# A change to a kernel

A Trainium2 kernel in Tile. Each change is traced through the code before it is run; then its result is given, and at the end why.

## The inputs

From the reference program:

~~~python
D_MODEL = 1024
BATCH = 1
SEQ = 512
DEPTH = 2
GRID_W = 64
CTX_LEN = 256
HEAD_DIM = 64
MIX_WIDTH = D_MODEL
A_HEADS = MIX_WIDTH // (2 * HEAD_DIM)
A_WIDTH = A_HEADS * HEAD_DIM
DECAY_LORA = 64
ICLR_LORA = 64
GATE_LORA = 128
B_HEADS = MIX_WIDTH // (2 * HEAD_DIM)
B_KV_HEADS = 2
WINDOW = 128
BLOCK = 128
C_HEADS = MIX_WIDTH // (2 * HEAD_DIM)
NA_KH = 8
NA_KW = 16
NA_QC = 16
NA_KC = 32
D_HEADS = MIX_WIDTH // (2 * HEAD_DIM)
D_KV_HEADS = 2
D_FF = 4 * D_MODEL
ROPE_BASE = 10000.0
NORM_EPS = 1e-6
GN_EPS = 64e-5
NEG_INF = -1e30
ATTN_SCALE = HEAD_DIM ** -0.5
N_EVEN = (DEPTH + 1) // 2
N_ODD = DEPTH // 2
A_IN = 3 * A_WIDTH + 2 * DECAY_LORA + 2 * ICLR_LORA + GATE_LORA
B_IN = (B_HEADS + 2 * B_KV_HEADS) * HEAD_DIM
C_IN = 3 * C_HEADS * HEAD_DIM
D_IN = (D_HEADS + 2 * D_KV_HEADS) * HEAD_DIM
EVEN_IN = A_IN + B_IN
ODD_IN = C_IN + D_IN
kernel_name = "hybrid_rwkv7_window_natten_gqa_diffusion_trunk"
~~~

The reference program's inputs, by name, type and shape:

~~~text
x: float32 [1, 512, 1024]
c: float32 [1, 1024]
ctx: float32 [1, 256, 1024]
c_ctx: float32 [1024]
w_ada: float32 [2, 1024, 6144]
b_ada: float32 [2, 6144]
g_pre_mix: float32 [2, 1024]
g_post_mix: float32 [2, 1024]
g_pre_ff: float32 [2, 1024]
g_post_ff: float32 [2, 1024]
w_in_even: float32 [1, 1024, 2688]
w_in_odd: float32 [1, 1024, 2304]
w_out: float32 [2, 1024, 1024]
w_ff1: float32 [2, 1024, 4096]
w_ff2: float32 [2, 4096, 1024]
a_mu_prev: float32 [1, 1920]
a_mu_next: float32 [1, 1920]
a_w0: float32 [1, 2, 512]
a_w2: float32 [1, 2, 64, 512]
a_a0: float32 [1, 2, 512]
a_a2: float32 [1, 2, 64, 512]
a_g2: float32 [1, 128, 512]
a_k_k: float32 [1, 512]
a_k_a: float32 [1, 512]
a_r_k: float32 [1, 8, 64]
a_gn_w: float32 [1, 512]
a_gn_b: float32 [1, 512]
b_sink: float32 [1, 8]
c_rpb: float32 [1, 8, 15, 31]
d_q_gain: float32 [1, 64]
d_k_gain: float32 [1, 64]
~~~

## The kernel

This version passes the check below. Parts that the changes do not touch are left out, as marked.

~~~python
import math
from contextlib import ExitStack, contextmanager
import numpy as np
import concourse.bass as bass
import concourse.tile as tile
from concourse import bass_utils, mybir
from concourse._compat import with_exitstack
F32 = mybir.dt.float32
F32R = mybir.dt.float32r
AF = mybir.ActivationFunctionType
ALU = mybir.AluOpType
AX = mybir.AxisListType
PSUM = bass.MemoryType.PSUM
DRAM = bass.MemoryType.DRAM
D = 1024
KT = 8
L = 512
CTX = 256
T = L + CTX
# ... lines 20 to 26 stand in the diff
QS = 21
C0 = 6
ORDERED = {mybir.EngineType.PE, mybir.EngineType.Activation, mybir.EngineType.DVE, mybir.EngineType.SP}
NP = 8
NCH = 12
FWD = [8, 9, 10, 11] + list(range(8))
BWD = [11, 10, 9, 8] + list(range(7, -1, -1))
VEC = {}
_n = 0
for _name, _w in [("c", 8), ("cc", 8), ("bada0", 48), ("bada1", 48), ("gpm", 16), ("gqm", 16), ("gpf", 16), ("gqf", 16),
                  ("mup", 15), ("mun", 15), ("w0", 8), ("a0", 8), ("kk", 4), ("ka", 4), ("rk", 4), ("gnw", 4),
                  ("gnb", 4), ("qg", 1), ("kg", 1), ("sink", 8)]:
    VEC[_name] = slice(_n, _n + _w)
    _n += _w
# ... lines 41 to 47 stand in the diff
NCON = _n
def constants():
    con = np.zeros((128, NCON), np.float32)
    p = np.arange(128)
    con[:, CON["ident"]] = np.eye(128)
    blk = (p[:, None] // 64 == p[None, :] // 64).astype(np.float32)
    con[:, CON["bones"]] = blk
    con[:, CON["cent"]] = np.eye(128) - blk / 64.0
    con[:, CON["ones"]] = 1.0
# ... lines 57 to 65 stand in the diff
    col = (tok % 64).astype(np.float32)[None] * inv[:, None]
    ang = np.concatenate([row, col, row, col], 0)
    sgn = np.concatenate([-np.ones(32), np.ones(32)]).astype(np.float32)[:, None]
    rot = np.stack([np.tile(np.cos(ang), (2, 1)), np.tile(np.sin(ang) * sgn, (2, 1))], 1).astype(np.float32)
    j = np.arange(128)[None]
    q = p[:, None]
    con[:, CON["tri"]] = np.concatenate([np.where(j >= q, 0.0, NEG), np.where(j <= q, 0.0, NEG)], 1)
    con[:, CON["mhalf"]] = -0.5
    con[:, CON["sel"]] = (p[:, None] // 32 == np.arange(8)[None] // 2) & (p[:, None] % 32 == np.arange(8)[None] % 2)
    nm = np.zeros((128, 3, 256), np.float32)
    for i, m in enumerate((0, 1, 3)):
# ... lines 77 to 80 left out
    return con, nm, rot
# ... lines 82 to 85 left out
ROT = np.concatenate([np.arange(16), 32 + np.arange(16), 16 + np.arange(16), 48 + np.arange(16)])
E_ROT = [1920 + 128 * j for j in range(4)] + [2432]
O_ROT = [2048] + [1536 + 128 * j for j in range(4)]
def layout(i):
# ... lines 90 to 92 left out
    def mt(w, cols, rot=()):
        w = w.reshape(KT, 128, -1)
        r2 = np.concatenate([ROT, 64 + ROT])
# ... lines 96 to 121 left out
    con, nm, rot = constants()
    return {
# ... lines 124 to 136 left out
        "con": con,
# ... lines 138 to 140 left out
NAMES = ["xT", "cT", "vec", "wada", "we", "wo_in", "wout", "wf1", "wf2", "lw2", "la2", "lg2", "rpb", "con", "nm", "rot"]
@with_exitstack
def trunk(ctx: ExitStack, tc: tile.TileContext, xT, cT, vec_d, wada, we, wo_in, wout, wf1, wf2, lw2_d, la2_d, lg2_d,
          rpb_d, con_d, nm_d, rot_d, out):
    nc = tc.nc
    V, S, G, PE = nc.vector, nc.scalar, nc.gpsimd, nc.tensor
    tt, ts, stt = V.tensor_tensor, V.tensor_scalar, V.scalar_tensor_tensor
    def act(o, i, f=AF.Copy, **k):
        return S.activation(o, i, f, **k)
    def pool(name, bufs=1, **k):
        return tc.tile_pool(name=name, bufs=bufs, reuse_waits="tile", **k)
    cp = ctx.enter_context(pool("cp"))
    sp = ctx.enter_context(pool("sp", 4))
    dp = ctx.enter_context(pool("dp", space=DRAM))
    con = cp.tile([128, CON["tri"].start], F32, name="con")
    nc.sync.dma_start(con, con_d[:, :CON["tri"].start])
    vec = cp.tile([128, NVEC], F32, name="vec")
    nc.sync.dma_start(vec, vec_d)
    C = {k: con[:, s] for k, s in CON.items() if k != "tri"}
    VV = {k: vec[:, s] for k, s in VEC.items()}
    ident = C["ident"]
    PS = [None, None, None]
    @contextmanager
# ... lines 164 to 173 stand in the diff
    def aux():
        return PS[2].tile([128, 512], F32, name="ax")
    def split(o_hi, o_lo, x, eng=V):
        act(o_hi, x)
        eng.tensor_tensor(o_lo, x, o_hi.bitcast(F32), op=ALU.subtract)
    class Stream:
        def __init__(self, wp, srcs, raws, n, cols=None):
            self.wp, self.srcs, self.raws, self.n = wp, srcs, raws, n
            self.raw, self.got, self.taken = [], [], 0
        def load(self):
            while len(self.raw) < len(self.srcs) and len(self.raw) < len(self.got) + self.raws:
# ... lines 185 to 187 left out
                self.raw.append(t)
        def ahead(self, n, more=True, eng=V):
            while len(self.got) < min(len(self.srcs), self.taken + n):
# ... lines 191 to 196 left out
                self.got.append((hi, lo))
            if more:
                self.load()
        def take(self):
            if len(self.got) == self.taken:
                self.ahead(1)
# ... lines 203 to 206 left out
    def pow_mhalf(dst, src, n):
        G.tensor_tensor(dst, src, C["mhalf"][:, :n], op=ALU.pow)
    def rstd_bcast(acc, n, res):
# ... lines 210 to 219 left out
        pb = aux()
# ... lines 221 to 224 left out
    def square_sum(pl, h, sq, nb=1):
# ... lines 226 to 238 left out
    def residual(pl, l, sub, c, o, acc, h, store, nxt=None):
        n = h.shape[2]
        res = []
# ... lines 242 to 260 left out
    ts(th, th, 0.5, 0.5, op0=ALU.mult, op1=ALU.add)
    tt(si.rearrange("p k c -> p c k")[:, 0:2], th.rearrange("p (c k) -> p c k", c=2), cc.rearrange("p (c k) -> p c k", c=2), op=ALU.mult)
    mod = cp.tile([128, 2, 48, 2], F32, name="mod")
    def ada(wa, n, mk, which, eng):
        todo = [wada[l, q, kp] for l, q in which for kp in range(4)]
        got = []
        def load():
            if todo:
                w = wa.tile([128, 2, 512], F32, name="w_raw")
                eng.dma_start(w, todo.pop(0))
                got.append(w)
        for _ in range(n - 1):
            load()
        yield
        for l, q in which:
            ps = mk()
            for kp in range(4):
                w = got.pop(0)
                for k in range(2):
                    for j in range(4):
                        PE.matmul(ps[32 * j:32 * j + 32, 0:128], si[:, 2 * kp + k, :], w[:, k, j * 128:(j + 1) * 128],
                                  start=kp + k == 0, stop=kp == 3 and k == 1)
                yield
                load()
            rows = sp.tile([128, 128], F32, name="adar", bufs=2)
            act(rows, ps[:, 0:128])
            yield
            pt = ps[:, 256:264]
            PE.matmul(pt, rows, C["sel"], start=True, stop=True)
            bb = VV[f"bada{l}"][:, 4 * q:4 * q + 4]
            tt(mod[:, l, 4 * q:4 * q + 4, :], pt.rearrange("p (a b) -> p a b", b=2),
               bb.unsqueeze(2).to_broadcast([128, 4, 2]), op=ALU.add)
# ... lines 293 to 307 left out
    scr = dp.tile([21, 128, T], F32, name="scr")
# ... lines 309 to 316 left out
    def heads_rstd(pl, x, n, ops, out, name="t0", bufs=2, **k):
# ... lines 318 to 330 left out
        pb = wide()
# ... lines 332 to 334 left out
    def head_norm(pl, x, gain, n):
        pb = []
        yield from heads_rstd(pl, x[:, :n], n, lambda o, i: ts(o, i, 1.0 / 64, 1e-6, op0=ALU.mult, op1=ALU.add), pb)
        stt(x[:, :n], x[:, :n], gain, pb[0][:, :n], op0=ALU.mult, op1=ALU.mult)
    def product(w, uh, ul, a, b, step=8):
# ... lines 340 to 347 left out
    def columns(W, ms, uh, ul, done, parts=lambda m: ((0, L), (L, T))):
# ... lines 349 to 383 left out
    def vtok(pl, vfm, nt=6):
        v = pl.tile([128, nt, 128], F32, name="v")
        pt = wide()
# ... lines 387 to 402 left out
    def soft_t(P, n, PT, mk):
        h = (n + 1) // 2 if n > 4 else n
        for k0, k1 in ((0, h), (h, n)):
            if k1 > k0:
                pt = mk()
# ... lines 408 to 461 left out
    def units(us, n):
# ... lines 463 to 471 left out
        for u in range(len(us)):
            g, nxt = (us[u + 1] if u + 1 < len(us) else None), None
            for it in items:
                yield it
                for _ in range(n):
                    if g is not None:
                        try:
                            next(g)
                        except StopIteration as e:
                            g, nxt = None, e.value
            while g is not None:
# ... lines 483 to 485 left out
                except StopIteration as e:
                    g, nxt = None, e.value
            items = nxt
    def units_b(bt):
        env = {}
        def unit(jp):
            if jp == 0:
                env["rot"] = rot_table(bt)
                env["tri"] = bt.tile([128, 256], F32, name="tri")
# ... lines 495 to 520 left out
            def stacks():
# ... lines 522 to 526 left out
                return qs, bt.tile([128, T], F32, name="om")
            held = []
            for blk in range(6):
# ... lines 530 to 533 left out
                st = 512 - nl * 128
# ... lines 535 to 554 left out
    def units_d(dt, scr, out):
        env = {}
# ... lines 557 to 608 left out
    def units_c(ct, nm, need, begun, mk, out):
        def unit(pr):
            bias = []
            for h in range(2):
                hd = 2 * pr + h
                bs = ct.tile([128, 3, 256], F32, name=f"bias{h}", bufs=2)
# ... lines 615 to 636 left out
            pt = wide()
# ... lines 638 to 641 left out
            pt = mk()
# ... lines 643 to 651 left out
            for m in range(4):
                s0 = min(max(16 * m - 8, 0), 32)
# ... lines 654 to 673 left out
    c3 = lambda a: a.rearrange("p (c t) -> p c t", t=64)
    def mix_setup(rc):
# ... lines 676 to 680 left out
        G.memset(scan, 1.0)
        G.memset(scan[:, 0::64], 0.0)
        w0h = rc.tile([128, 16], F32, name="w0h")
        ts(w0h, vec[:, VEC["w0"].start:VEC["a0"].stop], 0.5, None, op0=ALU.mult)
        kkh = rc.tile([128, 4], F32, name="kkh")
        ts(kkh, VV["kk"], 0.5, None, op0=ALU.mult)
        kah = rc.tile([128, 4], F32, name="kah")
        ts(kah, VV["ka"], 0.5, None, op0=ALU.mult)
        oka = rc.tile([128, 4], F32, name="oka")
        ts(oka, VV["ka"], -0.5, 1.0, op0=ALU.mult, op1=ALU.add)
        ldc = rc.tile([128, 1], F32, name="ldc")
        V.memset(ldc, -0.5 * EM05)
        E = [rc.tile([128, NCH, 66], F32, name=f"E{d}") for d in range(2)]
        for e in E:
            G.memset(e[:, :, 0:1], 1.0)
            G.memset(e[:, :, 65:66], 1.0)
        wl = rc.tile([128, T], F32, name="wl")
        al = rc.tile([128, T], F32, name="al")
        return dict(lw2=lw2, la2=la2, scan=scan, w0h=w0h, kkh=kkh, kah=kah, oka=oka, ldc=ldc, E=E, wl=wl, al=al)
    def mix_lora(R):
        for j, a in enumerate((R["wl"], R["al"])):
            nc.sync.dma_start(a, scr[j])
        act(R["wl"], R["wl"], AF.Tanh)
    def mix_gate(ct):
        lg2 = ct.tile([128, 512], F32, name="lg2")
        nc.sync.dma_start(lg2, lg2_d)
        gl = ct.tile([128, T], F32, name="gl")
        nc.sync.dma_start(gl, scr[2])
# ... lines 709 to 715 stand in the diff
        r = rt.tile([128, T], F32, name="r")
        k = rt.tile([128, T], F32, name="k")
        nc.sync.dma_start(k, scr[3 + 3 * p + 1])
        nc.sync.dma_start(r, scr[3 + 3 * p])
        yield
        yield
        pb = []
        yield from heads_rstd(rt, k, T, lambda o, i: ts(o, i, 1e-24, None, op0=ALU.max), pb, "t", NT0, scale=VV["kk"][:, p:p + 1])
        kk = rt.tile([128, T], F32, name="kk")
        stt(kk, k, R["kkh"][:, p:p + 1], pb[0][:, :T], op0=ALU.mult, op1=ALU.mult)
        yield
        E, EI, IC = R["E"], [], []
        for d in range(2):
            ds = slice(d * 64, d * 64 + 64)
            def lora(wt, src, bias, o):
                ps = wide()
                for a, b in ((0, L), (L, T)):
                    PE.matmul(ps[:, a:b], wt[ds, p * 128:(p + 1) * 128], src[ds, a:b], start=True, stop=True)
# ... lines 734 to 744 left out
            IC.append(lora(R["la2"], R["al"], R["w0h"][:, 8 + d * 4 + p:8 + d * 4 + p + 1], rt.tile([128, T], F32, name=f"ic{d}")))
            yield
            act(E[d][:, :, 1:65], c3(cum), AF.Exp)
            act(cum, cum, AF.Exp, scale=-1.0)
            EI.append(cum)
            yield
        yield FRONT
# ... lines 752 to 782 stand in the diff
                nc.sync.dma_start(nscr[p, i0:i0 + 24].rearrange("i s t -> s i t"), xv[o:o + 32, :, 32 * b:32 * b + 32])
        N = iv.tile([128, 32, 32], F32, name="N")
        nc.sync.dma_start(N[0:96], nscr[p])
        X = iv.tile([128, 32, 32], F32, name="X")
# ... lines 787 to 793 stand in the diff
            a, b = s + 1, 31 - s
            pr = iv.tile([128, 256], F32, name="pr")
            tv = pr[0:96, 0:a * b].rearrange("p (i t) -> p i t", t=b)
            tt(tv, X[0:96, 0:a, s:s + 1].to_broadcast([96, a, b]), N[0:96, s:s + 1, s + 1:32].to_broadcast([96, a, b]), op=ALU.mult)
            tt(X[0:96, 0:a, s + 1:32], X[0:96, 0:a, s + 1:32], tv, op=ALU.add)
            if s % 2:
                yield QUIET if s > QS else None
        V.tensor_copy(N[0:96].rearrange("p s i -> p i s"), X[0:96])
        nc.sync.dma_start(xscr[p], X[0:96])
        nc.sync.dma_start(tscr[p], N[0:96])
        w1 = rt.tile([128, T], F32, name="xw")
        for d in range(2):
            for b in range(2):
                o = d * 64 + b * 32
                i0 = d * 48 + b * 24
                nc.sync.dma_start(xv[o:o + 32, :, 32 * b:32 * b + 32], xscr[p, i0:i0 + 24].rearrange("i s t -> s i t"))
# ... lines 810 to 832 stand in the diff
            for i in range(12):
                for o in (0, 64):
                    PE.matmul(pw[o + 32:o + 64, i * 32:i * 32 + 32], xv[o:o + 32, 12 * q + i, 32:64], w1[o:o + 32, (12 * q + i) * 32:(12 * q + i) * 32 + 32], start=True, stop=True)
            for o in (0, 64):
                act(w1[o + 32:o + 64, q * 384:q * 384 + 384], pw[o + 32:o + 64, 0:384])
            yield
        for q in range(2):
# ... lines 840 to 977 stand in the diff
        ts(n12, n12, 1.0 / 64, 64e-5, op0=ALU.mult, op1=ALU.add)
# ... lines 979 to 1004 stand in the diff
        tt(dst, pb[:, :T], v, op=ALU.mult)
        yield
        pg = wide()
        for a, b in ((0, L), (L, T)):
            PE.matmul(pg[:, a:b], gate[0][:, p * 128:(p + 1) * 128], gate[1][:, a:b], start=True, stop=True)
        g = ct.tile([128, T], F32, name="g")
        act(g, pg[:, :T])
        p3w["gate"] = g
        yield
    def mix_last(p, y, ct, dst, g, mk):
        sq = ct.tile([128, T], F32, name="t", bufs=2)
        n12 = sp.tile([128, 12], F32, name="n12")
        r12 = sp.tile([128, 12], F32, name="r12")
        act(sq, y.rearrange("p c f -> p (c f)"), AF.Square)
        V.tensor_reduce(n12, sq.rearrange("p (c f) -> p c f", f=64), axis=AX.X, op=ALU.add)
        ts(n12, n12, 1.0 / 64, 64e-5, op0=ALU.mult, op1=ALU.add)
        pow_mhalf(r12, n12, 12)
        for a, b in ((0, 256), (256, T)):
            c0, c1 = a // 128, b // 128
            yv = y[:, c0:c1].rearrange("p c (h f) -> p (c h) f", h=2)
            tt(yv, yv, r12[:, 2 * c0:2 * c1].unsqueeze(2).to_broadcast([128, 2 * (c1 - c0), 64]), op=ALU.mult)
            pt = mk()
            for j in range(c0, c1):
                PE.transpose(pt[:, (j - c0) * 128:(j - c0 + 1) * 128], y[:, j, :], ident)
            stt(dst[:, a:b], pt[:, :b - a], VV["gnw"][:, p:p + 1], dst[:, a:b], op0=ALU.mult, op1=ALU.add)
            stt(dst[:, a:b], dst[:, a:b], VV["gnb"][:, p:p + 1], g[:, a:b], op0=ALU.add, op1=ALU.mult)
            yield
    def drain(*gs, fill=lambda: None):
        gs = list(gs)
        while gs:
            for g in list(gs):
                if next(g, gs) is gs:
                    gs.remove(g)
            fill()
    mixs = [ExitStack() for _ in range(4)]
    res = {}
    p3w = {}
    preps = {}
    sts = [mixs[0].enter_context(pool("st0")), None]
    def until(g, mark):
        for t in g:
            if t == mark:
                return
            yield t
# ... lines 1049 to 1053 left out
    def first():
# ... lines 1055 to 1058 left out
    with psum(2, 2), pool("pat", 2, space=PSUM) as pat, pool("wp", side="right") as wp, pool("ub", 1, side="right") as ub:
        uh, ul = utiles(ub)
        ms = [19, 20, 15, 16, 17, 18] + list(range(15))
        W = Stream(wp, [we[m] for m in ms], 2, 3)
        PS[2] = pat
# ... lines 1064 to 1073 left out
        def normalise(h, n, rs):
            pb = aux()
# ... lines 1076 to 1088 left out
        def scaled(ip, h, c, a, b):
# ... lines 1090 to 1093 left out
            for k0 in (0, 4):
                v = value(k0)
                for k in range(k0, k0 + 4):
                    act(uh[k][:, a:b], v)
                    nxt = value(k + 1) if k < k0 + 3 else None
# ... lines 1099 to 1103 left out
        with tc.manual_schedule(engines=ORDERED):
# ... lines 1105 to 1127 left out
            sc = scaled(ip, hl, 0, 0, L)
# ... lines 1129 to 1133 left out
            pair = wide()
# ... lines 1135 to 1175 left out
        R = mix_setup(mixs[1].enter_context(pool("rc")))
        btx = ExitStack()
        with pool("po", 1, side="right") as pp:
            bt = btx.enter_context(pool("bt", 1, side="right"))
            cur = {}
            def done(m, a, b, ps):
# ... lines 1182 to 1190 left out
                if b == T:
                    nc.scalar.dma_start(scr[m], o)
            for n, m in enumerate(ms[:3]):
                done(m, 0, L, first_ps[n])
            for n, m in enumerate(ms[:3]):
                ps = one()
                some(ps, ws[n], L, T, 0, KT)
                W.ahead(min(n + 1, 2))
                done(m, L, T, ps)
            cg = columns(W, ms[3:], uh, ul, done)
            for _ in range(C0):
                next(cg)
            mk = lambda: pat.tile([128, 512], F32, name="ax")
            ab = attend(bt, units(units_b(bt), 1), mk, 5)
            n, due = 24, 0.0
            while next(cg, "end") != "end":
                n += 1
                due += RATE1 if ab else RATE2
                while due >= 1:
                    due -= 1
                    if ab and next(ab, "end") == "end":
                        ab = None
                        btx.close()
                        rt, iv = (mixs[q].enter_context(pool(("rt", "iv")[q - 2])) for q in (2, 3))
                    if ab is None and n > 6 * 12 + 3:
                        if early is None:
                            mix_lora(R)
                            early = first()
                        next(early, None)
            if ab:
                drain(ab)
                btx.close()
                rt, iv = (mixs[q].enter_context(pool(("rt", "iv")[q - 2])) for q in (2, 3))
            if early is None:
                mix_lora(R)
                early = first()
    p3w.update(x=ctx.enter_context(ExitStack()), m=ctx.enter_context(ExitStack()))
# ... lines 1228 to 1264 stand in the diff
                    for x in mixs[::-1]:
                        x.close()
                    p3w["W"] = ffstream(p3w["x"].enter_context(pool("wp3")), 0)
                    m0 = p3w["m0"] = p3w["m"].enter_context(pool("m0"))
                    p3w["last"] = m0.tile([128, T], F32, name="last")
                    yield from bonus(3, tl, res, gate, p3w["last"])
                    mh = m0.tile([128, KT, 256], F32R, name="mh")
                    ml = m0.tile([128, KT, 256], F32R, name="ml")
                    p3w["mh"] = mh, ml
                    for j in range(8):
                        for _ in range(3):
                            yield
                        p3w["W"].ahead(j + 1)
                        if j in (5, 6):
                            a, b = ((4, 8), (0, 3))[j - 5]
                            if a:
                                mr = m0.tile([128, 4, 256], F32, name="mr")
                            else:
                                mr = tl.tile([128, T], F32, name="t", bufs=2).rearrange("p (k t) -> p k t", k=3)
                            nc.sync.dma_start(mr, mixd[a:b, :, 0:256].rearrange("k p t -> p k t"))
                            split(mh[:, a:b], ml[:, a:b], mr)
            bg = behind()
            due = [0.0, 0.0]
            t = None
# ... lines 1289 to 1311 stand in the diff
            pass
    for l in range(2):
        for sub in range(2):
            for w in ("pre", "post"):
                if (l, sub, w) != (0, 0, "pre"):
                    mods(l, sub, w)
    GROUPS = [(0, slice(0, 256)), (0, slice(256, 512)), (1, slice(512, 768))]
    pend = []
    def tick():
        if pend and next(pend[0], pend) is pend:
            pend.pop(0)
    def flush():
        while pend:
            tick()
    def out_ff(l, W, ub, nxt, om=None):
# ... lines 1327 to 1330 left out
        def matmuls(o, pairs):
            step = 12 if o.shape[-1] <= 256 else 6
            for n, (a, b) in enumerate(pairs):
                PE.matmul(o, a, b, start=n == 0, stop=n == len(pairs) - 1)
                if n % step == step - 1:
                    tick()
        own = ExitStack()
        oa = None
        def down(m, tok, fs, f2, first=False):
            ps = one()[:, 0:tok.stop - tok.start]
            matmuls(ps, three(lambda k: f2[k][0][:, m, :], lambda k: f2[k][1][:, m, :],
                              lambda k: fs[k][0][:, tok], lambda k: fs[k][1][:, tok], 4))
            if first:
# ... lines 1344 to 1346 left out
        with pool("op", 1, side="right") as op:
            mx = ExitStack()
            mp = mx.enter_context(pool("mp", 1, side="right"))
            def mixed(gi):
                if not l and gi == 0:
                    return p3w["mh"]
                own = mp if l or gi == 1 else p3w["m0"]
                mh = own.tile([128, KT, 256], F32R, name="mh", bufs=1 + l)
                ml = own.tile([128, KT, 256], F32R, name="ml", bufs=1 + l)
                for k in (4, 0):
                    n = 4
                    if om is None:
                        n = 4 if k else 3
                        mr = p3w["m0"].tile([128, 4, 256], F32, name="mr")[:, :n]
                        nc.sync.dma_start(mr, mixd[k:k + n, :, groups[gi][1]].rearrange("k p t -> p k t"))
                    else:
                        mr = om[:, k:k + 4, groups[gi][1]]
# ... lines 1364 to 1403 left out
            def up(fs, j, tok):
# ... lines 1405 to 1481 left out
    with ExitStack() as p3:
        W = p3w["W"]
# ... lines 1484 to 1517 left out
    with ExitStack() as p5:
        atx, dtx, colx, pss = (p5.enter_context(ExitStack()) for _ in range(4))
        om1 = p5.enter_context(pool("om1")).tile([128, KT, L], F32, name="om")
        at = atx.enter_context(pool("at", 1))
# ... lines 1522 to 1529 left out
        def done4(m, a, b, ps):
# ... lines 1531 to 1536 left out
            elif m < 14:
                if a == 0:
                    c["w"] = at.tile([128, 4, 8, 32], F32, name="vw", bufs=2)
                    pr_ = ps.rearrange("p (r c) -> p r c", c=64)
                    for i in range(4):
                        s0 = min(max(16 * i - 8, 0), 32)
# ... lines 1543 to 1556 left out
        def step():
            nonlocal W5
            if cgs and 4 - len(cgs) < begun + 2 and next(cgs[0], "end") == "end":
                cgs.pop(0)
                if not cgs:
                    colx.close()
                    ubx.close()
                    wp5 = p5.enter_context(pool("wp5", side="right"))
                    W5 = ffstream(wp5, 1)
        for _ in range(6):
# ... lines 1567 to 1582 left out
        for _ in attend(at, items(), aux, 6):
# ... lines 1584 to 1594 left out
        for _ in out_ff(1, W5, ub, None, om1):
            pass
def kernel(**inputs):
# ... lines 1598 to 1601 left out
    for name in NAMES:
        a = np.ascontiguousarray(arrs[name])
        arrays[f"in_{name}_dram"] = a
        args.append(nc.dram_tensor(f"in_{name}_dram", a.shape, mybir.dt.from_np(a.dtype), kind="ExternalInput").ap())
# ... lines 1606 to 1611 left out
~~~

## The check

Each version is built for the chip and then run in the instruction-level simulator with its race detector on. The run must end, and the outputs must be finite and agree with the reference within bounds. A version can fail by a data race, a semaphore race, a deadlock, NaN or inf, wrong values, a read of memory that it has not written, or a refusal by the build. The simulator fills memory that was never written with NaN and refuses most reads of bytes that still belong to an earlier tile. Tile gives a tile its slot at its first write; tiles of one tag take their slots in the order in which the code first writes them, while other ready work may be reordered; a deadlock over slots is found when the kernel is built.

## Change 1, to the kernel above

~~~diff
--- before.py
+++ after.py
@@ -20,7 +20,7 @@
 NFF = 32
 NEG = -1.0e30
 EM05 = math.exp(-0.5)
-RATE1, RATE2, RATE3, RATE4 = 2.0, 1.5, 1.8, 1.2
+RATE1, RATE2, RATE3, RATE4, RATE5 = 2.0, 1.5, 1.8, 0.7, 0.5
 QUIET = "quiet"
 FRONT = "front"
 MERGE = "merge"
@@ -41,7 +41,7 @@
 NVEC = _n
 CON = {}
 _n = 0
-for _name, _w in [("ident", 128), ("bones", 128), ("cent", 128), ("ones", 1), ("bo2", 2), ("mab", 64), ("mg", 256),
+for _name, _w in [("ident", 128), ("bones", 128), ("cent", 128), ("ones", 1), ("bo2", 2), ("mab", 64), ("mr", 384),
                   ("mhalf", 12), ("sel", 8), ("tri", 256)]:
     CON[_name] = slice(_n, _n + _w)
     _n += _w
@@ -57,9 +57,8 @@
     con[:, CON["bo2"]] = (p[:, None] // 64 == np.arange(2)[None]).astype(np.float32)
     s = p[:, None] % 64
     t = np.arange(64)[None]
-    up = p[:, None] >= 64
     con[:, CON["mab"]] = s < t
-    con[:, CON["mg"]] = np.concatenate([(s < t) & up, s <= t, (s < t) & ~up, s + t <= 63], 1)
+    con[:, CON["mr"]] = np.concatenate([np.tile(s <= t, (1, 3)), np.tile(s + t <= 63, (1, 3))], 1)
     inv = (np.float32(10000.0) ** (-np.arange(16, dtype=np.float32) / np.float32(16))).astype(np.float32)
     tok = np.arange(L)
     row = (tok // 64).astype(np.float32)[None] * inv[:, None]
@@ -164,10 +163,13 @@
     def psum(n1, n2, n3=0):
         with ExitStack() as es:
             for q, n in enumerate((n1, n2, n3)):
+                PS[q] = PS[q] if q == 2 else None
                 if n:
                     PS[q] = es.enter_context(pool(f"ps{q}", n, space=PSUM))
             yield
     def one():
+        if PS[0] is None:
+            return wide()[:, 0:512]
         return PS[0].tile([128, 512], F32, name="x1")
     def wide():
         return PS[1].tile([128, 1024], F32, name="b2")
@@ -709,7 +711,6 @@
         act(gl, gl, AF.Tanh, scale=0.5)
         ts(gl, gl, 0.5, 0.5, op0=ALU.mult, op1=ALU.add)
         return lg2, gl
-    merged = {}
     def prep(p, R, rt, iv, sts, res, between):
         def tmp():
             return rt.tile([128, T], F32, name="t", bufs=NT0)
@@ -752,31 +753,33 @@
         st = sts[p % 2]
         XI = st.tile([128, NCH, 2, 64], F32, name="XI")
         xv = XI.rearrange("p c h t -> p (c h) t")
-        wc = st.tile([128, 2, NCH], F32, name="wc")
-        AR = [st.tile([128, NCH, 128], F32, name=f"ar{d}") for d in range(2)]
+        wc = st.tile([128, 2, NCH + 1], F32, name="wc")
+        AR = st.tile([128, NCH, 4, 64], F32, name="ar")
         BK = [st.tile([128, NCH, 128], F32, name=f"bk{d}") for d in range(2)]
         side = lambda d: (slice(0, 64), slice(64, 128))[::1 - 2 * d]
         rev = lambda a, d: a[:, :, ::-1] if d else a
+        PARTS = (((slice(0, 4), slice(8, 12)), (slice(4, 12), slice(0, 8))), ((slice(None, None, -1), slice(0, 12)),))
         for d in range(2):
-            ar, bk = AR[d], BK[d]
-            bs = side(d)[0]
-            ds = slice(d * 64, d * 64 + 64)
-            stt(rev(ar[:, :, 0:64], d), c3(kk), -2.0, E[d][:, :, 2 * d:2 * d + 64], op0=ALU.mult, op1=ALU.mult)
+            bk = BK[d]
+            for st_, ch in PARTS[d]:
+                stt(rev(AR[:, st_, d], d), c3(kk)[:, ch], -2.0, E[d][:, ch, 2 * d:2 * d + 64], op0=ALU.mult, op1=ALU.mult)
             yield
             be = tmp()
             stt(be, IC[d], 1.0, kk, op0=ALU.add, op1=ALU.mult)
             yield
-            tt(rev(bk[:, :, bs], d), c3(be), c3(EI[d]), op=ALU.mult)
-            yield
-            for c0 in (0, 4, 8):
-                pg = wide().rearrange("p (h c t) -> p h c t", h=2, t=64)
-                for c in range(4):
+            tt(rev(bk[:, :, side(d)[0]], d), c3(be), c3(EI[d]), op=ALU.mult)
+            yield
+        for s0 in (0, 4, 8):
+            pg = wide().rearrange("p (h c t) -> p h c t", h=2, t=64)
+            for c in range(4):
+                for d in range(2):
                     for h in range(2):
                         hs = slice(h * 64, h * 64 + 64)
-                        PE.matmul(pg[ds, h, c, :], bk[hs, c0 + c, bs], ar[hs, c0 + c, 0:64], start=True, stop=True)
-                tt(XI[ds, c0:c0 + 4].rearrange("p c h t -> p h c t"), pg[ds, :, 0:4],
-                   C["mab"][ds].unsqueeze(1).unsqueeze(1).to_broadcast([64, 2, 4, 64]), op=ALU.mult)
-                yield QUIET if d else None
+                        PE.matmul(pg[d * 64:d * 64 + 64, h, c, :], BK[d][hs, (FWD, BWD)[d][s0 + c], side(d)[0]], AR[hs, s0 + c, d, :], start=True, stop=True)
+            tt(XI[:, s0:s0 + 4].rearrange("p c h t -> p h c t"), pg[:, :, 0:4],
+               C["mab"].unsqueeze(1).unsqueeze(1).to_broadcast([128, 2, 4, 64]), op=ALU.mult)
+            yield
+        for d in range(2):
             for b in range(2):
                 o = d * 64 + b * 32
                 i0 = d * 48 + b * 24
@@ -787,7 +790,8 @@
         G.memset(X[0:96], 0.0)
         G.memset(X[0:96].rearrange("p a b -> p (a b)")[:, 0::33], 1.0)
         for d in range(2):
-            act(wc[:, d, :], E[d][:, :, 1 if d else 64])
+            for st_, ch in PARTS[d]:
+                act(wc[:, d, 1:][:, st_], E[d][:, ch, 1 if d else 64])
             act(IC[d], IC[d], AF.Identity, scale=R["kah"][:, p:p + 1], bias=R["oka"][:, p:p + 1])
             yield QUIET
         for s in range(31):
@@ -810,23 +814,19 @@
             nc.sync.dma_start(w1[d * 64:d * 64 + 32].rearrange("s (i t) -> s i t", t=32), tscr[p, d * 48:d * 48 + 24].rearrange("i s t -> s i t"))
         for _ in between():
             yield QUIET
-        v = st.tile([128, T], F32, name="v")
-        nc.sync.dma_start(v, scr[3 + 3 * p + 2])
-        vr = st.tile([128, T], F32, name="vr")
         kds = st.tile([128, T], F32, name="kds")
         for d in range(2):
-            ar, bk = AR[d], BK[d]
             kd = tmp() if d else kds
-            tt(kd, IC[d], k, op=ALU.mult)
+            G.tensor_tensor(kd, IC[d], k, op=ALU.mult)
             yield QUIET
-            tt(rev(bk[:, :, side(d)[1]], d), c3(kd), c3(EI[d]), op=ALU.mult)
+            tt(rev(BK[d][:, :, side(d)[1]], d), c3(kd), c3(EI[d]), op=ALU.mult)
             yield QUIET
-            tt(ar[:, :, 64:128], c3(r), E[d][:, :, 1:65], op=ALU.mult)
+            for st_, ch in PARTS[d]:
+                tt(AR[:, st_, 2 + d], c3(r)[:, ch], E[d][:, ch, 1:65], op=ALU.mult)
             yield QUIET
-        act(c3(vr)[:, :, ::-1], c3(v))
-        tt(kds, kds, kd, op=ALU.add)
+        G.tensor_tensor(kds, kds, kd, op=ALU.add)
         stt(kds, kds, VV["rk"][:, p:p + 1], r, op0=ALU.mult, op1=ALU.mult)
-        res[p] = (AR, BK, XI, v, vr, wc, kds)
+        res[p] = (AR, BK, XI, wc, kds)
         yield MERGE
         for q in range(2):
             pw = one()
@@ -840,138 +840,181 @@
             pw = one()
             for i in range(12):
                 for o in (0, 64):
-                    merged[p] = PE.matmul(pw[o:o + 32, i * 32:i * 32 + 32], w1[o + 32:o + 64, (12 * q + i) * 32:(12 * q + i) * 32 + 32], xv[o + 32:o + 64, 12 * q + i, 32:64], start=True, stop=True)
+                    PE.matmul(pw[o:o + 32, i * 32:i * 32 + 32], w1[o + 32:o + 64, (12 * q + i) * 32:(12 * q + i) * 32 + 32], xv[o + 32:o + 64, 12 * q + i, 32:64], start=True, stop=True)
             for o in (0, 64):
                 act(xv[o:o + 32, 12 * q:12 * q + 12, 32:64], pw[o:o + 32, 0:384].rearrange("p (i t) -> p i t", t=32))
             yield
-    def mix_state(sc):
-        SS = [sc.tile([128, 2, 128], F32, name=f"S{i}") for i in range(2)]
-        ZZ = [sc.tile([128, 2, 2, 2, 64], F32, name=f"Z{i}") for i in range(2)]
-        BD = sc.tile([128, 2, 2, 2, 128], F32, name="bd")
-        for b in SS + ZZ + [BD]:
-            G.memset(b, 0.0)
-        return SS, ZZ, BD
-    def chunks(p, y, ct, pch, bufs, res):
-        SS, ZZ, BD = bufs
-        AR, BK, XI, v, vr, wc, kds = res[p]
-        nxt = {}
-        def pair(ii):
-            return ((FWD[2 * ii], FWD[2 * ii + 1]), (BWD[2 * ii], BWD[2 * ii + 1]))
-        def pre_d(ii):
-            for d, (c, e) in enumerate(pair(ii)):
+    NB = 3
+    def chunks(p, y, ct, pch, res):
+        AR, BK, XI, wc, kds = res[p]
+        half = lambda q: slice(q * 64, q * 64 + 64)
+        HD = [(h, d) for h in range(2) for d in range(2)]
+        ch = (FWD, BWD)
+        v = ct.tile([128, T], F32, name="v")
+        nc.sync.dma_start(v, scr[3 + 3 * p + 2])
+        py = pch.tile([128, 2, 512], F32, name="py")
+        pd = pch.tile([128, 128], F32, name="pd")
+        yp = py[:, :, 0:384].rearrange("p h (c f) -> p h c f", f=64)
+        B = [{} for _ in range(NCH // NB)]
+        last = None
+        env = {}
+        def chain(*a, **k):
+            nonlocal last
+            if last is None:
+                last = PE.matmul(*a, **k)
+            else:
+                with tc.issue_after(last.ins):
+                    last = PE.matmul(*a, **k)
+        def factors(b):
+            pt = wide()[:, 0:NB * 256].rearrange("p (x h k) -> p h x k", x=2 * NB, h=2)
+            BT = B[b]["BT"] = ct.tile([128, 2, 2 * NB, 128], F32, name="BT", bufs=2)
+            for d in range(2):
+                for i in range(NB):
+                    PE.transpose(pt[:, :, d * NB + i], BK[d][:, ch[d][NB * b + i], :], ident)
+            act(BT[:, :, :, 0:64], pt)
+            XA = B[b]["XA"] = ct.tile([128, NB, 2, 128], F32, name="XA", bufs=2)
+            pw = wide()
+            pt = pw[:, 0:NB * 128].rearrange("p (i h k) -> p i h k", i=NB, h=2)
+            for i in range(NB):
+                PE.transpose(pt[:, i], AR[:, NB * b + i, 0:2].rearrange("p d t -> p (d t)"), ident)
+            pv = pw[:, 512:512 + NB * 128].rearrange("p (i f) -> p i f", i=NB)
+            vr = ct.tile([128, NB, 64], F32, name="vr", bufs=2)
+            c0 = BWD[NB * b + NB - 1]
+            act(vr[:, ::-1, ::-1], c3(v)[:, c0:c0 + NB])
+            for i in range(NB):
+                for d in range(2):
+                    c = FWD[NB * b + i]
+                    PE.matmul(pv[half(1 - d), i], vr[:, i] if d else v[:, c * 64:c * 64 + 64], C["cent"], start=True, stop=True)
+            act(XA[:, :, :, 64:128], pt)
+            Z = B[b]["Z"] = ct.tile([128, NB, 2, 2, 64], F32, name="Z", bufs=2)
+            for d in range(2):
+                act(Z[half(1 - d), :, d].rearrange("p i h v -> p i (h v)"), pv[half(1 - d)])
+        def masked(b):
+            AK = B[b]["AK"] = ct.tile([128, 2, NB, 64], F32, name="AK")
+            pa = wide().rearrange("p (h x) -> p h x", h=2)[:, :, 0:NB * 64].rearrange("p h (i t) -> p h i t", i=NB)
+            for i in range(NB):
+                for h, d in HD:
+                    PE.matmul(pa[half(1 - d), h, i], BK[d][half(h), ch[d][NB * b + i], half(1 - d)], AR[half(h), NB * b + i, d], start=True, stop=True)
+            tt(AK, pa, C["mab"].unsqueeze(1).unsqueeze(1).to_broadcast([128, 2, NB, 64]), op=ALU.mult)
+            pr = wide().rearrange("p (h x) -> p h x", h=2)[:, :, 0:NB * 128].rearrange("p h (x t) -> p h x t", t=64)
+            for d in range(2):
+                for i in range(NB):
+                    for j in range(2):
+                        for h in range(2):
+                            PE.matmul(pr[half(j), h, d * NB + i], BK[d][half(h), ch[d][NB * b + i], half(j)], AR[half(h), NB * b + i, 2 + d], start=True, stop=True)
+            tt(B[b]["BT"][:, :, :, 64:128], pr, C["mr"].rearrange("p (x t) -> p x t", t=64).unsqueeze(1).to_broadcast([128, 2, 2 * NB, 64]), op=ALU.mult)
+        def own(b):
+            AK, Z, XA = (B[b][x] for x in ("AK", "Z", "XA"))
+            px = wide()[:, 0:NB * 128].rearrange("p (i h v) -> p i h v", i=NB, h=2)
+            for i in range(NB):
+                for h, d in HD:
+                    PE.matmul(px[half(d), i, h], AK[half(1 - d), h, i], Z[half(1 - d), i, d, h], start=True, stop=True)
+            act(XA[:, :, :, 0:64], px)
+        def solved(b):
+            Z, XA = B[b]["Z"], B[b]["XA"]
+            pu = wide()[:, 0:NB * 256].rearrange("p (i h x) -> p i h x", i=NB, h=2)
+            for i in range(NB):
+                for h, d in HD:
+                    PE.matmul(pu[half(d), i, h], XI[half(d), NB * b + i, h], XA[half(d), i, h], start=True, stop=True)
+            act(XA[:, :, :, 64:128], pu[:, :, :, 64:128])
+            for d in range(2):
+                act(Z[half(d), :, d], pu[half(d), :, :, 0:64])
+        def local(b):
+            BT, Z = B[b]["BT"], B[b]["Z"]
+            pn = wide()[:, 0:NB * 128].rearrange("p (i d v) -> p i d v", i=NB, d=2)
+            for i in range(NB):
+                for d in range(2):
+                    for h in range(2):
+                        PE.matmul(pn[half(h), i, d], BT[:, h, d * NB + i, 0:64], Z[:, i, d, h], start=True, stop=True)
+            N = B[b]["N"] = ct.tile([128, NB, 2, 64], F32, name="Nb", bufs=2)
+            act(N, pn)
+            for i in range(NB):
                 for h in range(2):
-                    hs = slice(h * 64, h * 64 + 64)
-                    a = AR[d][hs, c:c + 2, :] if d == 0 else AR[d][hs, e:e + 2, :][:, ::-1, :]
-                    act(BD[hs, :, d, h, :], a)
-        def pre_g(i):
-            pg = one().rearrange("p (d h t) -> p d h t", d=2, h=2)
-            for d, c in enumerate((FWD[i], BWD[i])):
-                PE.matmul(pg[:, d].rearrange("p h t -> p (h t)"), BK[d][:, c, :], BD[:, i % 2, d].rearrange("p h t -> p (h t)"), start=True, stop=True)
-            Gs = ct.tile([128, 2, 2, 128], F32, name="Gs", bufs=4)
-            tt(Gs, pg, C["mg"].rearrange("p (d t) -> p d t", d=2).unsqueeze(2).to_broadcast([128, 2, 2, 128]), op=ALU.mult)
-            nxt["G", i] = Gs
-        def pre_t(ii):
-            pt = one().rearrange("p (s d t) -> p s d t", s=2, d=2)
-            for d, cc_ in enumerate(pair(ii)):
-                for s in range(2):
-                    PE.transpose(pt[:, s, d, :], BK[d][:, cc_[s], :], ident)
-            bt = ct.tile([128, 2, 2, 128], F32, name="bt", bufs=2)
-            act(bt, pt)
-            nxt["t", ii] = bt
-        def pre_v(ii):
-            Zt = ZZ[ii % 2]
-            pv = one()[:, 0:256].rearrange("p (s f) -> p s f", s=2)
-            for s in range(2):
-                for d, vv in ((0, v), (1, vr)):
-                    o = 64 - d * 64
-                    c = pair(ii)[d][s]
-                    PE.matmul(pv[o:o + 64, s, :], vv[:, c * 64:c * 64 + 64], C["cent"], start=True, stop=True)
+                    for d in range(2):
+                        c = ch[d][NB * b + i]
+                        first = not b and not i
+                        o, x, y_ = yp[half(c % 2), h, c // 2], BT[:, h, d * NB + i, 64:128], Z[:, i, d, h]
+                        if first:
+                            env["y"] = PE.matmul(o, x, y_, start=True, stop=False)
+                        else:
+                            with tc.issue_after(env["y"].ins):
+                                PE.matmul(o, x, y_, start=False, stop=False)
+        def passed(b):
+            BT, XA = B[b]["BT"], B[b]["XA"]
+            i0 = 0 if b else 1
+            pm = wide().rearrange("p (d x) -> p d x", d=2)[:, :, 0:NB * 128].rearrange("p d (i k) -> p d i k", i=NB)
+            for i in range(i0, NB):
+                s = NB * b + i
+                for d in (1, 0):
+                    for q in range(2):
+                        for h in range(2):
+                            chain(pm[half(h), d, i, half(q)], ident[half(h), half(h)],
+                                  AR[half(h), s, 2 + d] if q else ident[half(h), half(h)], start=not q, stop=False)
+                for d in (1, 0):
+                    for h in range(2):
+                        chain(pm[half(h), d, i], XA[half(d), i, h, 64:128], BT[half(d), h, d * NB + i], start=False, stop=True)
+            MQ = B[b]["MQ"] = ct.tile([128, 2, NB, 128], F32, name="MQ", bufs=2)
+            tt(MQ[:, :, i0:], pm[:, :, i0:], wc[:, :, NB * b + i0:NB * b + NB].unsqueeze(3).to_broadcast([128, 2, NB - i0, 128]), op=ALU.mult)
+        X = None
+        def step(b, i):
+            nonlocal X
+            s = NB * b + i
+            N = B[b]["N"][:, i]
+            if not s:
+                X = N
+                return
+            MQ, St = B[b]["MQ"], X
+            if s < NCH - 1:
+                for d in range(2):
+                    for h in range(2):
+                        PE.matmul(pd[half(h), half(d)], MQ[half(h), d, i, 0:64], St[half(h), d], start=True, stop=True)
+                X = ct.tile([128, 2, 64], F32, name="x", bufs=2)
+                tt(X, pd.rearrange("p (d v) -> p d v", d=2), N, op=ALU.add)
             for d in range(2):
-                o = 64 - d * 64
-                act(Zt[o:o + 64, :, d].rearrange("p s h v -> p s (h v)"), pv[o:o + 64])
-        pre_d(0)
-        pre_g(0)
-        yield
-        pre_g(1)
-        pre_d(1)
-        pre_t(0)
-        yield
-        pre_v(0)
-        yield "begin"
-        St = None
-        chb = None
-        for i in range(NCH):
-            ii, s = divmod(i, 2)
-            Gs, bt = nxt["G", i], nxt["t", ii]
-            cd = (FWD[i], BWD[i])
-            Zt = ZZ[ii % 2][:, s]
-            cha = pch.tile([128, 512], F32, name="cha", bufs=2)
-            chb = pch.tile([128, 512], F32, name="chb")
-            pr, py, pu, pd = cha[:, 0:128], cha[:, 128:256], chb[:, 0:128], chb[:, 128:384]
-            for h in range(2):
-                for d in range(2):
-                    PE.matmul(pr[d * 64:d * 64 + 64, h * 64:h * 64 + 64], Gs[:, d, h, 0:64], Zt[:, d, h, :], start=h == 0, stop=not i and h == 1)
-            if i:
-                for d in range(2):
-                    PE.matmul(pr[d * 64:d * 64 + 64, 0:128], AR[d][:, cd[d], 0:64], St[:, d, :], start=False, stop=True)
-            rr = ct.tile([128, 128], F32, name="rr")
-            act(rr, pr)
-            if i + 2 < NCH:
-                pre_g(i + 2)
-                if s == 1 and ii + 2 < 6:
-                    pre_d(ii + 2)
-            yield
-            for h in range(2):
-                for d in range(2):
-                    ds = slice(d * 64, d * 64 + 64)
-                    PE.matmul(pu[ds, h * 64:h * 64 + 64], XI[ds, cd[d], h, :], rr[ds, h * 64:h * 64 + 64], start=True, stop=True)
-            act(Zt[0:64, 0].rearrange("p h v -> p (h v)"), pu[0:64, 0:128])
-            act(Zt[64:128, 1].rearrange("p h v -> p (h v)"), pu[64:128, 0:128])
-            if i:
-                for d in range(2):
-                    PE.matmul(py[d * 64:d * 64 + 64, 0:128], AR[d][:, cd[d], 64:128], St[:, d, :], start=True, stop=False)
-            if ii < 5:
-                (pre_t, pre_v)[s](ii + 1)
-            yield
-            if i < NCH - 1:
-                Sn = SS[i % 2]
-                for d in range(2):
-                    PE.matmul(pd[:, d * 128:d * 128 + 128], bt[:, s, d, :], Zt[:, d].rearrange("p h v -> p (h v)"), start=True, stop=True)
-                for d in range(2):
-                    w = wc[:, d, cd[d]:cd[d] + 1]
-                    if i:
-                        sw = ct.tile([128, 128], F32, name="sw", bufs=2)
-                        G.tensor_scalar(sw, St[:, d, :], w, None, op0=ALU.mult)
-                    for h in range(2):
-                        hs = slice(h * 64, h * 64 + 64)
-                        q = slice(d * 128 + h * 64, d * 128 + h * 64 + 64)
-                        if i:
-                            stt(Sn[hs, d, hs], pd[hs, q], w[hs], sw[hs, hs], op0=ALU.mult, op1=ALU.add)
-                        else:
-                            ts(Sn[hs, d, hs], pd[hs, q], w[hs], None, op0=ALU.mult)
-                St = Sn
-            for h in range(2):
-                for d in range(2):
-                    PE.matmul(py[d * 64:d * 64 + 64, h * 64:h * 64 + 64], Gs[:, d, h, 64:128], Zt[:, d, h, :], start=not i, stop=not i or h == 1)
-            for d in range(2):
-                c = cd[d]
-                first = FWD.index(c) < BWD.index(c) if d == 0 else BWD.index(c) < FWD.index(c)
-                ys = y[c % 2 * 64:c % 2 * 64 + 64, c // 2, :]
-                if first:
-                    act(ys, py[d * 64:d * 64 + 64])
-                else:
-                    tt(ys, py[d * 64:d * 64 + 64], ys, op=ALU.add)
-            yield
+                c = ch[d][s]
+                for h in range(2):
+                    with tc.issue_after(env["y"].ins):
+                        PE.matmul(yp[half(c % 2), h, c // 2], MQ[half(h), d, i, 64:128], St[half(h), d], start=False, stop=True)
+        nb = NCH // NB
+        for b in range(nb + 1):
+            if b < nb:
+                factors(b)
+                yield
+            if b:
+                local(b - 1)
+                yield
+            if b < nb:
+                masked(b)
+                yield
+            if b:
+                passed(b - 1)
+                yield
+            if b < nb:
+                own(b)
+                yield
+            if b:
+                step(b - 1, 0)
+                yield
+            if b < nb:
+                solved(b)
+                yield
+            if b:
+                for i in range(1, NB):
+                    step(b - 1, i)
+                    yield
+        act(y.rearrange("p c (h f) -> p h c f", h=2), yp)
+        yield
     def mix_out(p, y, gate, ct, res):
-        v, kds = res[p][3], res[p][6]
+        kds = res[p][4]
+        v = ct.tile([128, T], F32, name="t", bufs=2)
+        nc.sync.dma_start(v, scr[3 + 3 * p + 2])
         yv = y.rearrange("p c (h f) -> p (c h) f", h=2)
         yf = y.rearrange("p c f -> p (c f)")
         sq = ct.tile([128, T], F32, name="t", bufs=2)
         act(sq, yf, AF.Square)
         pb = wide()
-        with tc.issue_after(merged[p + 1].ins):
-            for a, b in ((0, L), (L, T)):
-                PE.matmul(pb[:, a:b], C["bones"], kds[:, a:b], start=True, stop=True)
+        for a, b in ((0, L), (L, T)):
+            PE.matmul(pb[:, a:b], C["bones"], kds[:, a:b], start=True, stop=True)
         yield
         n12 = sp.tile([128, 12], F32, name="n12")
         V.tensor_reduce(n12, sq.rearrange("p (c f) -> p c f", f=64), axis=AX.X, op=ALU.add)
@@ -979,26 +1022,26 @@
         r12 = sp.tile([128, 12], F32, name="r12")
         pow_mhalf(r12, n12, 12)
         yield
-        bv = ct.tile([128, T], F32, name="t", bufs=2)
+        bv = v
         tt(bv, pb[:, :T], v, op=ALU.mult)
         yield
         tt(yv, yv, r12.unsqueeze(2).to_broadcast([128, 12, 64]), op=ALU.mult)
         yield
         pt = wide()
-        with tc.issue_after(merged[p + 1].ins):
-            for j in range(6):
-                PE.transpose(pt[:, j * 128:(j + 1) * 128], y[:, j, :], ident)
+        for j in range(6):
+            PE.transpose(pt[:, j * 128:(j + 1) * 128], y[:, j, :], ident)
         stt(bv, pt[:, :T], VV["gnw"][:, p:p + 1], bv, op0=ALU.mult, op1=ALU.add)
         yield
         pg = wide()
-        with tc.issue_after(merged[p + 1].ins):
-            for a, b in ((0, L), (L, T)):
-                PE.matmul(pg[:, a:b], gate[0][:, p * 128:(p + 1) * 128], gate[1][:, a:b], start=True, stop=True)
+        for a, b in ((0, L), (L, T)):
+            PE.matmul(pg[:, a:b], gate[0][:, p * 128:(p + 1) * 128], gate[1][:, a:b], start=True, stop=True)
         stt(bv, bv, VV["gnb"][:, p:p + 1], pg[:, :T], op0=ALU.add, op1=ALU.mult)
         nc.scalar.dma_start(mixd[p], bv)
         yield
     def bonus(p, ct, res, gate, dst):
-        v, kds = res[p][3], res[p][6]
+        kds = res[p][4]
+        v = ct.tile([128, T], F32, name="t", bufs=2)
+        nc.sync.dma_start(v, scr[3 + 3 * p + 2])
         pb = wide()
         for a, b in ((0, L), (L, T)):
             PE.matmul(pb[:, a:b], C["bones"], kds[:, a:b], start=True, stop=True)
@@ -1228,37 +1271,28 @@
     with ExitStack() as p2:
         def side(name, n=1):
             return p2.enter_context(pool(name, n, side="right"))
-        sts[1], mx, ct, tl, wa = side("st1"), side("mx"), side("ct"), side("tl"), side("wa", 4)
-        bufs = mix_state(mx)
-        p2.enter_context(psum(2, 1))
+        sts[1], ct, tl, wa = side("st1"), side("ct"), side("tl"), side("wa", 3)
+        p2.enter_context(psum(0, 2))
         pch = p2.enter_context(pool("pch", 1, space=PSUM))
         pad = p2.enter_context(pool("pad", 1, space=PSUM))
         mk = lambda: pad.tile([128, 512], F32, name="ad")
-        ag = ada(wa, 4, mk, [(0, q) for q in range(4, 12)] + [(1, q) for q in range(12)], nc.sync)
-        ys = [tl.tile([128, 6, 128], F32, name=f"y{j}") for j in range(2)]
+        ag = ada(wa, 3, mk, [(0, q) for q in range(4, 12)] + [(1, q) for q in range(12)], nc.sync)
+        y = tl.tile([128, 6, 128], F32, name="y")
         for t in early:
             if t != QUIET:
                 next(ag, None)
         gate = mix_gate(tl)
-        go_ = chunks(0, ys[0], ct, pch, bufs, res)
-        for _ in until(go_, "begin"):
-            pass
-        for _ in preps[0]:
-            pass
+        for t in preps[0]:
+            next(ag, None)
         for p in range(4):
-            cg, ahead, n = go_, [], 0
+            cg, n = chunks(p, y, ct, pch, res), 0
             def behind():
                 def out():
-                    return mix_out(p - 1, ys[(p - 1) % 2], gate, tl, res) if p else ()
+                    return mix_out(p - 1, y, gate, tl, res) if p else ()
                 if p < 3:
                     between[0] = out
                     yield from until(preps[p + 1], MERGE)
                     yield from front(p + 2)
-                    g = chunks(p + 1, ys[(p + 1) % 2], ct, pch, bufs, res)
-                    ahead.append(g)
-                    while n < 3 * NCH - 3:
-                        yield QUIET
-                    yield from until(g, "begin")
                     yield from preps[p + 1]
                 else:
                     yield from out()
@@ -1289,23 +1323,21 @@
             for _ in cg:
                 n += 1
                 due[0] += RATE3
+                due[1] += RATE4
                 while due[0] >= 1:
                     due[0] -= 1
-                    t = next(bg, None)
-                if t != QUIET:
-                    due[1] += RATE4
+                    next(bg, None)
                 while due[1] >= 1:
                     due[1] -= 1
                     next(ag, None)
-            n = 3 * NCH
             for t in bg:
-                if t != QUIET:
+                due[1] += RATE5
+                while due[1] >= 1:
+                    due[1] -= 1
                     next(ag, None)
-            if p < 3:
-                go_ = ahead[0]
         for _ in ag:
             pass
-        end = mix_last(3, ys[1], tl, p3w["last"], p3w["gate"], mk)
+        end = mix_last(3, y, tl, p3w["last"], p3w["gate"], mk)
         next(end)
         split(*(m[:, 3] for m in p3w["mh"]), p3w["last"][:, 0:256])
         for _ in end:
~~~

### Trace

1. Hunks in order.
- Rates: RATE4 changed, RATE5 added.
- CON: "mg" (256) becomes "mr" (384 = 6×64); `up` dropped.
- `psum`/`one`: PS[0] may be None; `one()` then takes half a `wide()` tile (tag b2).
- `merged` removed.
- prep: `wc` [128,2,13], `AR` [128,12,4,64] in step order, XI in step order, `wc` written through PARTS.
- prep tail: `v`, `vr` leave `st`; the `kd` product and the `kds` sum move to GpSimd; res has 5 entries.
- `chunks` rewritten: `py` 2 banks, `pd`, tags BT, XA, vr, Z, AK, Nb, MQ, x.
- `mix_out`/`bonus`: load `v` into tag t (bufs 2); `bv = v`; `issue_after` removed.
- p2: `psum(0, 2)`, `wa` 3, one `y`, new driving loop.

2. PSUM space in p2: b2 is 2 slots × 2 banks = 4, `py` 2, `pd` 1, `ad` 1. Total 8 of 8, so it fits. `wa` with `ada(wa, 3, …)` preloads 2 and loads after each pop: 3 live at most. The SBUF total cannot be formed from the printed lines.

3. PARTS, d=0: steps 0:4 take chunks 8:12 and steps 4:12 take chunks 0:8, which is FWD. d=1: step j takes chunk 11−j, which is BWD = 11..0. The gram uses `BK[d][hs, (FWD, BWD)[d][s0 + c]]` with `AR[hs, s0 + c, d]`: same chunk on both sides. h=0 and h=1 are row tiles and land at columns 0..255 and 512..767 of `pg`, separate banks. XI is consumed as `XI[half(d), NB*b+i, h]`, step order on both ends.

4. Is `wc[:, :, 0]` read? Writes are `wc[:, d, 1:][:, st_]`, columns 1..12. The read is `wc[:, :, NB*b + i0 : NB*b + NB]`: b=0 gives 1:3 through `i0 = 0 if b else 1`, b=1 3:6, b=3 9:12. Column 0 stays untouched. Step s reads the decay of step s−1, applied to X kept before decay: X_s = (w·(I + A'ᵀB))ᵀ X_{s−1} + N_s, the scale per partition k. That is consistent. `MQ[:, :, 0]` of batch 0 is unwritten, and `if not s: X = N; return` skips it.

5. GpSimd: `IC`, `k`, `kd`, `kds` are all SBUF, fp32, same partitions. Legal.

6. `factors`: is `pt[:, :, d*NB+i]` a workable output? The view "(x h k)" puts h at step 64, so each transpose writes 128 contiguous columns at x·128; x=0..3 in bank 0, x=4,5 in bank 1. BT cols 0:64 come from this copy, 64:128 from `masked`. `vr[:, ::-1, ::-1]` with c0 = BWD[2] = 9 gives vr[0] = chunk 11 reversed; b=3 gives c0 = 0, vr[0] = chunk 2 = BWD[9]. `pv` sits at 512..895. Z: half(1−d) from `pv`, half(d) from `solved`; `own` reads only half(1−d), `local` runs after `solved`. Every read has its writer.

7. Row tiles within one bank. `pa`, `pr`: row tile h, bank h. `px[half(d), i, h]` and `pu`: row tile varies with d, and so does the output partition half, so the quadrants differ. `pd[half(h), half(d)]`: row tile h writes partition half h. `step` writes `yp[half(c%2), h]` from row tile h into bank h.

8. `passed`, bank d, one i. Identity matmuls run on row tile half(h) into `pm[half(h), d, i]`; the closing ones run on row tile half(d). Order: identities d=1 (h0q0, h1q0, h0q1, h1q1), identities d=0, then XA matmuls d=1 (h0, h1), d=0 (h0, h1). So `pm[half(0), 1, i]` is written from row tile 0 and later accumulated from row tile 1; `pm[half(1), 0, i]` from row tile 1 (the last identity) and, two matmuls on, from row tile 0. Same bank, same quadrant, different row tiles. The Trainium skill, PSUM — Partial Sum Buffer, states that two TensorE writes from different row tiles into one bank × quadrant collide and software must synchronise them. `chain` uses `tc.issue_after`, a NoSync edge: order of issue, no wait. The intervening matmuls narrow the window but no printed line waits on completion. The suspicion stays open.

9. Written-bits in `passed`: q=0 start clears bank d on half(h); q=1 overwrites on clear bits; the XA matmul adds on 128 columns. The next i clears bits only after i is closed, held in order by `chain`. Values are right.

10. Written-bits in `py`. `first = not b and not i` holds for both d and both h. FWD[0]=8: half(0), column 4; BWD[0]=11: half(1), column 5. So each bank × half gets one start. `env["y"]` ends as the last of the four; matmuls start and complete in program order on TensorE, and `issue_after` orders the later products relative to that one. The other three firsts share `BT`/`Z` readiness and precede it in code. Parities (8,11), (9,10), (10,9): later visits add where set and overwrite where clear. All 12 chunks get written, so `act(y…, yp)` reads 6×64 full columns. `stop=True` in `step` is followed by further `start=False` writes from `local(b)`; the PSUM page says the last flag has no effect on hardware. `local` writes with 128 rows, `step` with 64 rows, into the same bank; data dependencies through N and MQ separate some pairs.

11. One `y`: who reads it, when? `mix_out(p−1, y)` runs from `behind()`; `chunks(p)` writes `y` at its very end. `chunks` yields: b=0 4, b=1..3 9 each, b=4 5, then the act: 36 yields before it, so about 64 `next(bg)` calls at RATE3 1.8. For p<3, bg starts at `preps[p+1]`, whose position depends on `front`, left out. From FRONT: 6 + 3 + 2 + 15 = 26 yields to `between()`, plus 6 in `mix_out`: 32 < 64. From the start of prep add about 10–15: still below 64. For p=3 `out()` comes first. The reads precede the overwrite in code order, and Tile tracks the WAR.

12. Tag t in `tl` (bufs 2): `v` and `sq` in `mix_out`, with `bv = v` in place, so two live. Wide slots: `pb` is held across two yields while `chunks` allocates; each chunk stage is consumed inside its call, but with rotation of two slots a chunk tile may need `pb`'s slot before `tt(bv, pb…)` is traced. Between `pb` and its read lie two bg steps, at most two chunk stages (four tiles for factors/masked). These cycle on the free slot if allocation is from the free pool; release of `pb` needs only `v` and the DVE. `heads_rstd` holds none across a yield. No cycle is shown. `bonus` takes one more t tile, read at once. Double-buffered BT, XA, Z, Nb, MQ: batch b−1 dies before b+1 is written; X = N of batch 0 is last read in `step(0,1)`, before `local(2)`.

13. Weighing. No space, unwritten-read or index fault appears. The one open point is step 8: different row tiles accumulating into one bank × quadrant with only issue order between them, possible as a bank conflict. The order (1, 0) puts the first crossing pair four matmuls apart and the second two apart, and the accumulation itself relies on in-order matmul completion. A slot deadlock on b2 ranks below. The riskiest access is the closing matmul in `passed`, ordered by `with tc.issue_after(last.ins)`. The forecast is a pass, with a PSUM race as the main alternative.

Verdict before the run: it passes the check (chance of passing: 57 in 100).

### Result

The version failed with a data race.

~~~text
PsumBankConflict: PSUM bank conflict (core 0): PE WRITE(b2_3946) and the earlier PE WRITE(b2_3946) both use PSUM bank 1, partitions 0-31, and nothing orders them: the earlier instruction is PE instruction #2203 and engine PE is only synchronized with PE instructions through #2176. PSUM collision: two Tensor Engine matmuls from different row tiles (stationary operands at SBUF partitions 0 and 64, tiling mode 64x64) write the same PSUM bank quadrant (partitions 0-63 and 0-63) without ordering. The PE array runs different row tiles of one tiling mode concurrently; on trn2 this is NRT error 1004 (PSUM_COLLISION) at 4 or more fp32 columns per matmul and silently wrong sums at 1-2 columns.
Prior Instruction I-3949 :  PE Matmult out=[dt.float32@b2_3946_set+704:[[1024, 64], [1, 64]]] in=[dt.float32@ar_2900_set+448:[[3072, 64], [1, 64]], dt.float32@con_63_set:[[855, 64], [1, 64]]] start_tensor_calc=False stop_tensor_calc=False tile_size=(64, 64) tile_position=(0, 0) 
Current Instruction I-3955 :  PE Matmult out=[dt.float32@b2_3946_set+640:[[1024, 64], [1, 128]]] in=[dt.float32@BT_3633_set+98816:[[1536, 64], [1, 128]], dt.float32@XA_3641_set+49472:[[768, 64], [1, 64]]] start_tensor_calc=False stop_tensor_calc=True tile_size=(64, 64) tile_position=(64, 0) 
~~~

## Trying a fix

Step 8 found this fault. I-3949 is the identity product for `d=1`, `i=1`, `h=0`, `q=1` (column 704, tile position (0, 0)); I-3955 is the closing product at column 640, tile position (64, 0). The identity products must leave 64-row tiles, after which bank `d` receives 64-row products from row tile `d` only.

~~~diff
--- before.py
+++ after.py
@@ -949,6 +949,6 @@
                     for q in range(2):
                         for h in range(2):
-                            chain(pm[half(h), d, i, half(q)], ident[half(h), half(h)],
-                                  AR[half(h), s, 2 + d] if q else ident[half(h), half(h)], start=not q, stop=False)
+                            chain(pm[half(h), d, i, half(q)], ident[:, half(h)],
+                                  AR[:, s, 2 + d] if q else ident[:, half(h)], start=not q, stop=False)
                 for d in (1, 0):
                     for h in range(2):
~~~

Contracting all 128 rows with `ident[:, half(h)]` selects the same rows, since the other half of the stationary operand is zero and `AR` is written on every partition. Those products span both row tiles, so no two row tiles of one mode meet in a bank quadrant; `local` and `step` already mix these modes in `py`. What remains is a fault behind the first: the `py` accumulation. A pass is more likely than not. Chance of passing: 70 in 100.

The patched version stopped with an error in the simulator.

~~~text
RuntimeError: I-4108: start=False matmul into py_3630 outside an open accumulation group in that PSUM bank (none started, already stopped, or the data belongs to another group): missing start=True?
~~~

### A second try, on top of the first

The first fault is gone: the bank conflict in `passed` no longer shows. The one that it hid is in `py`. I-4108 is a `start=False` product in `py` where no group is open. `local(0)` opens one group per bank and partition half, with `stop=False`. Then `step` sends every product with `stop=True`, the slip. In `step(0, 1)`, `BWD[1]` is chunk 10, which closes half 0 of both banks; in `step(0, 2)`, `FWD[2]` is chunk 10 again, and `local(1)` also adds later. The message does not say which of these is I-4108. This repair closes each group only at its last product. Step 11 writes `FWD[11]` = 7 and `BWD[11]` = 0 for both heads: each bank and half once. The closers must also be issued last.

~~~diff
--- before.py
+++ after.py
@@ -939,5 +939,5 @@
                         else:
                             with tc.issue_after(env["y"].ins):
-                                PE.matmul(o, x, y_, start=False, stop=False)
+                                env["y"] = PE.matmul(o, x, y_, start=False, stop=False)
         def passed(b):
             BT, XA = B[b]["BT"], B[b]["XA"]
@@ -975,5 +975,5 @@
                 for h in range(2):
                     with tc.issue_after(env["y"].ins):
-                        PE.matmul(yp[half(c % 2), h, c // 2], MQ[half(h), d, i, 64:128], St[half(h), d], start=False, stop=True)
+                        env["y"] = PE.matmul(yp[half(c % 2), h, c // 2], MQ[half(h), d, i, 64:128], St[half(h), d], start=False, stop=s == NCH - 1)
         nb = NCH // NB
         for b in range(nb + 1):
~~~

Each of the four regions of `py` now has one start and, at `s == NCH - 1`, one stop, after every other product in it; the unpatched `pr` of the earlier kernel used one start and one stop over several columns and passed. The updated `env["y"]` keeps that order and follows program order, so it adds no cycle. Later phases of the change remain unrun: the tail of `p == 3` and the numbers could still fail. Chance of passing: 76 in 100.

The patched version passed the check.

The run confirms that both faults are gone and the numbers agree; the patched version was not run on a chip. The patch cures both. It gives up the 64-row tiling of the identity products. The reassignments of `env["y"]` also order more products of `py`, and no run tested them without the `stop` change. "The identity products must leave 64-row tiles" is too strong: a wait for completion between the row tiles would order them too.

## Why change 1 failed

By the Trainium skill, PSUM — Partial Sum Buffer, different row tiles may not write one bank × quadrant unsynchronised, and software has to keep them apart. `tc.issue_after` gives an order of issue and no wait. Before the change `pr` and `py` took 128-row products only, and the 64-row products into `pu` had their row tile and output half both set by `ds`.

The second rule comes from the simulator's message: in this kernel a `start=False` product needs a group that is still open in its bank. The old `py` met it, since each step started its own groups and stopped each at its last product. The change made one group per bank and partition half last over all 12 steps but kept `stop=True` on every product that `step` sends into `py`, in steps 1 to 11.

By that page two such writes that overlap on the chip end the run with status 1004 at these widths. The last flag, by the same page, has no observable effect on hardware, so the `stop` change only meets the simulator's rule; it removes no fault that the chip would meet. The slot deadlock on b2 that the trace ranked second did not occur in the patched version.

The trace in hindsight. Step 8 found the first fault: "Same bank, same quadrant, different row tiles" and "no printed line waits on completion". Step 13 kept it as the main alternative but forecast a pass, calling the closing matmul "ordered by `with tc.issue_after(last.ins)`", the edge that step 8 had itself called "order of issue, no wait". It assumed unchecked that in-order completion and a few matmuls in between keep row tiles apart.

The distances were also miscounted. In `chain` order the d=1, h=0 pair is third and ninth, six apart, not "four matmuls apart". The d=0, h=1 pair is eighth and twelfth, four apart, not "two matmuls on".

Step 10 saw the second fault too: "`stop=True` in `step` is followed by further `start=False` writes". It let that go because the flag has no effect on hardware. The check also runs the simulator, which refuses such a write, and step 13 did not carry the point over.

To carry over. When a change writes one PSUM bank and quadrant from several matmuls of fewer than 128 rows in one tiling mode, whether at the same columns or at others, list the start partition of each stationary operand per bank and quadrant. Two different starts with only `tc.issue_after` between them are a conflict, and matmuls issued in between do not count as ordering. For each bank and quadrant, also check that `stop=True` stands only on the last product of its group: the simulator can refuse a later `start=False`, as it did here, even though the flag does nothing on the chip.
